# A change to a kernel

A Trainium2 kernel in raw Bass. Each change is traced through the code before it is run; then its result is given, and at the end why.

## The inputs

From the reference program:

~~~python
D_MODEL = 1024
BATCH = 1
SEQ = 256
DEPTH = 2
N_MIXERS = 2
NORM_EPS = 1e-6
GDN_K_HEADS = 8
GDN_V_HEADS = 16
GDN_HEAD_K = 128
GDN_HEAD_V = 128
GDN_CONV = 4
GDN_CHUNK = 64
GDN_QK = GDN_K_HEADS * GDN_HEAD_K
GDN_V = GDN_V_HEADS * GDN_HEAD_V
GDN_CONV_DIM = 2 * GDN_QK + GDN_V
GDN_PROJ = GDN_CONV_DIM + GDN_V + 2 * GDN_V_HEADS
SC_WIDTH = 2 * D_MODEL
SC_CONV = 3
SC_PROJ = 4 * SC_WIDTH
N_GDN_LAYERS = (DEPTH + 1) // 2
N_SC_LAYERS = DEPTH // 2
DEPTH_2 = 1
RET_HEADS = D_MODEL // 256
RET_QK_DIM = D_MODEL
RET_V_DIM = 2 * D_MODEL
RET_HEAD_QK = RET_QK_DIM // RET_HEADS
RET_HEAD_V = RET_V_DIM // RET_HEADS
RET_CHUNK = 128
ROPE_BASE = 10000.0
GN_EPS = 1e-5
CONV_DIM = D_MODEL
CONV_WIDTH = 31
LN_EPS = 1e-5
RMS_EPS = 1e-6
IN_SPLITS = (RET_QK_DIM, RET_QK_DIM, RET_V_DIM, RET_V_DIM, CONV_DIM, CONV_DIM, CONV_DIM, D_MODEL, D_MODEL)
IN_WIDTH = sum(IN_SPLITS)
_drawn_inputs = setup_inputs
def setup_inputs(seed=0):
    out = dict(first_inputs(seed))
    for name, value in second_inputs(seed + 1).items():
        if name != "x":
            out[name + "_2"] = value
    return out
def setup_inputs(seed=0):
    import zlib
    import numpy as np
    out = dict(_drawn_inputs(seed))
    spreads = {}
    factors = {'b_ada_2': 4.65,
     'pre_norm_g_2': 8.0,
     'conv_b_2': 23.637,
     'conv_ln_g_2': 8.0,
     'conv_ln_b_2': 42.948,
     'post_norm_g_2': 8.0}
    for name, (base, spread) in spreads.items():
        noise = np.random.default_rng([zlib.crc32(name.encode()), seed]).standard_normal(out[name].shape)
        drawn = base * np.exp(spread * noise) if base else spread * noise
        out[name] = __import__('jax').numpy.asarray(drawn.astype(out[name].dtype))
    for name, factor in factors.items():
        out[name] = (out[name] * factor).astype(out[name].dtype)
    return out
~~~

## The kernel

This version passes the check below. Parts that the changes do not touch are left out, as marked.

~~~python
import math
from contextlib import ExitStack
import numpy as np
import concourse.bass as bass
from concourse import mybir
F32 = mybir.dt.float32
F32R = mybir.dt.float32r
I32 = mybir.dt.int32
ACT = mybir.ActivationFunctionType
ALU = mybir.AluOpType
AX_X = mybir.AxisListType.X
P = 128
SEQ = 256
NT = SEQ // P
D = 1024
KT = D // P
# ... lines 17 to 24 left out
GQKV = 2 * GQK + GV
SCW = 2 * D
SCONV = 3
# ... lines 28 to 34 stand in the diff
NLEV = 7
# ... lines 36 to 45 stand in the diff
COUNT = dict(PHASES)
_g = 0
for _n, _c in PHASES:
    FIRST[_n] = _g
# ... lines 50 to 56 left out
V_PRE, V_PRE2, V_BADA, V_CB, V_LG, V_LB, V_C, V_SC = 0, 16, 24, 48, 56, 64, 72, 80
E_LEAST = 0.5 * math.log(RMS_EPS) - 0.1
G_ROW = 32
def build(nc, x_in, pre_norm_w, post_norm_w, gdn_w_in, gdn_conv_w, gdn_A_log, gdn_dt_bias, gdn_norm_w, gdn_w_out,
# ... lines 61 to 63 left out
    with ctx:
        def sem(name):
            return ctx.enter_context(nc.semaphore(name))
# ... lines 67 to 69 left out
        def at(name, offset, shape, dt=F32):
            return nc.alloc_sbuf_tensor_at(name, shape, dt, offset=offset)
# ... lines 72 to 81 left out
        K = 1024
# ... lines 83 to 88 left out
        hT_hi, hT_lo = at("hT_hi", o_hT, [P, KT, SEQ], F32R), at("hT_lo", o_hT + 8 * K, [P, KT, SEQ], F32R)
        yT_hi, yT_lo = at("yT_hi", o_yT, [P, 2 * KT, SEQ], F32R), at("yT_lo", o_yT + 16 * K, [P, 2 * KT, SEQ], F32R)
# ... lines 91 to 93 left out
        ident, ones = const[:, C_ID, :], const[:, C_ONE, :]
        o_row = room(4 * K)
        row = at("row", o_row, [P, D])
        nw_row = new("nw_row", [P, HD])
        par = new("par", [P, 4, P])
# ... lines 99 to 107 left out
        mod = new("mod", [P, 3 * KT])
        gain1, gain2 = new("gain1", [P, 2 * KT]), new("gain2", [P, KT])
        eps_r, eps_n = new("eps_r", [P, 1]), new("eps_n", [P, 1])
        warm = new("warm", [P, 3])
# ... lines 112 to 120 left out
        S = at("S", o_ar + 16 * K, [P, LIVE, NT, HG, P])
# ... lines 122 to 146 left out
        aP = at("aP", o_ar, [P, KT, CPAD + SEQ])
        cv = at("cv", o_ar + 9728, [P, KT, SEQ])
        o_q = o_ar + 9728 + 8 * K
        qkT = at("qkT", o_q, [P, 2 * KT, SEQ])
        vt = at("vt", o_q + 16 * K, [P, NT, 2 * D])
# ... lines 152 to 160 stand in the diff
        zc = at("zc", o_q, [P, KT, SEQ])
        gab = at("gab", o_q + 8 * K, [P, 2 * KT, SEQ])
        a2 = at("a2", o_q + 24 * K, [P, KT, SEQ])
        decay = at("decay", o_ada, [P, RH, 3 * P])
# ... lines 165 to 171 stand in the diff
            return psum[:, b, :].rearrange("p (a n) -> p a n", n=inner)
        raw_ready = [sem(f"raw_ready{s}") for s in range(RING)]
        hi_ready, lo_ready = sem("hi_ready"), sem("lo_ready")
        half_done = sem("half_done")
        bank_free = sem("bank_free")
# ... lines 177 to 182 left out
        row_loaded, decay_loaded, cleared, padded = (
            sem(n) for n in ("row_loaded", "decay_loaded", "cleared", "padded"))
        small_turned, small_ready = sem("small_turned"), sem("small_ready")
        pre_ss, pre_rstd, xn_ready = sem("pre_ss"), sem("pre_rstd"), sem("xn_ready")
        turned, hx_ready, hhi_ready, h_ready = (
            sem(n) for n in ("turned", "hx_ready", "hhi_ready", "h_ready"))
        y_ready, post_rstd = sem("y_ready"), sem("post_rstd")
        x_ready = sem("x_ready")
        out_done = sem("out_done")
        post_ss, post_std, pre_std, ln_rstd, o_std, gn_std = (
            sem(n) for n in ("post_ss", "post_std", "pre_std", "ln_rstd", "o_std", "gn_std"))
# ... lines 194 to 200 stand in the diff
        ba_hi_ready, ba_lo_ready, ba_done = sem("ba_hi_ready"), sem("ba_lo_ready"), sem("ba_done")
        beta_ready, gate_v, gate_a, g_ready = (
            sem(n) for n in ("beta_ready", "gate_v", "gate_a", "g_ready"))
# ... lines 204 to 224 left out
        yT_turned, yhi_ready, y_op_ready = sem("yT_turned"), sem("yhi_ready"), sem("y_op_ready")
# ... lines 226 to 229 left out
            sem(n) for n in ("glu_ready", "ang_step", "ang_ready", "trig_ready"))
        rp_step = sem("rp_step")
        sco_done, st_ready, ro_done, gn_step, gn_ready = (
# ... lines 233 to 240 stand in the diff
        qs_done, o1_ready, gn_rec, ln_mean = (
            sem(n) for n in ("qs_done", "o1_ready", "gn_rec", "ln_mean"))
        gate_diag, gate_row, row_mul = sem("gate_diag"), sem("gate_row"), sem("row_mul")
        block = ctx.enter_context(nc.Block())
        def loop(eng, n, step):
            if n == 1:
                step(0)
# ... lines 248 to 250 left out
        def half(ap, l, odd):
# ... lines 252 to 262 left out
        def _(sp):
            def cols(w, r0, c, n=CC):
                return w[r0:r0 + D, bass.ds(c, n)].rearrange("(k p) n -> p k n", p=P)
            def chunk(g, slot, src, wait=True):
                if wait:
                    sp.wait_ge(lo_ready, g * 2 - 2 * (RING - 1))
                sp.dma_start(raw[slot][:, :, :], src).then_inc(raw_ready[slot], 16)
            def phase(name, where, with_ada=False, start=0):
                g0 = FIRST[name]
                def step(i):
                    for j in range(4):
                        w, r0, c = where(i, j)
                        g = i * 4 + (g0 + j)
                        chunk(g, j, cols(w, r0, c))
                        if with_ada and j < ADA_SLOTS:
                            if not isinstance(i, int):
                                sp.wait_ge(ada_used, i * ADA_SLOTS + (j + 1 - ADA_SLOTS))
                            sp.dma_start(ada[j][:, :, :], cols(w_ada_2[0], 0, i * (ADA_SLOTS * P) + j * P, P)).then_inc(ada_ready[j], 16)
                if with_ada:
                    step(0)
                    start = 1
                if COUNT[name] // 4 - start > 1:
                    with sp.Fori(start, COUNT[name] // 4) as i:
                        step(i)
                else:
                    step(start)
# ... lines 289 to 309 left out
            for j in range(4):
                if j:
                    chunk(j, j, cols(gdn_w_in[0], 0, j * CC), wait=False)
            sp.wait_ge(padded, 1)
# ... lines 314 to 318 left out
            def two_halves(w):
                return lambda i, j: (w, j % 2 * D, i * 512 + j // 2 * CC)
# ... lines 321 to 324 left out
            sp.dma_start(row[:, :], post_norm_w[0:1, :].to_broadcast([P, D])).then_inc(row_loaded, 16)
            phase("gdn_out", two_halves(gdn_w_out[0]), start=1)
            sp.wait_ge(y_op_ready, KT)
            phase("sc_in", lambda i, j: (sc_w_in[0], 0, i * CC + (0, 2 * SCW, SCW, 3 * SCW)[j]), with_ada=True)
            sp.wait_ge(x_ready, NT)
            sp.dma_start(row[:, :], post_norm_w[1:2, :].to_broadcast([P, D])).then_inc(row_loaded, 16)
            sp.dma_start(decay[:, :, :], decays).then_inc(decay_loaded, 16)
            sp.dma_start(pos_i[:, :], positions_2.to_broadcast([P, SEQ])).then_inc(rope_loaded, 16)
            phase("sc_out", two_halves(sc_w_out[0]))
            win = w_in_2[0]
            o_k, o_v, o_zr, o_uv, o_ug, o_zc, o_g = 0, 2 * D, 4 * D, 6 * D, 7 * D, 8 * D, 9 * D
            phase("glu", lambda i, j: (win, 0, i * 512 + ((o_uv if j % 2 else o_ug) + j // 2 * CC)))
            sp.wait_ge(x_ready, 2 * NT)
            sp.dma_start(row[:, :], post_norm_g_2[0:1, :].to_broadcast([P, D])).then_inc(row_loaded, 16)
            phase("qk", lambda i, j: (win, 0, i * 1024 + (o_k + j * CC)))
            phase("v", lambda i, j: (win, 0, i * 1024 + (o_v + j * CC)))
# ... lines 341 to 348 stand in the diff
                    c = slice(q * D // OUT_PIECES, (q + 1) * D // OUT_PIECES)
                    sp.wait_ge(x_ready, 2 * NT + t * OUT_PIECES + q + 1)
# ... lines 351 to 354 left out
        def _(pe):
# ... lines 356 to 359 left out
            def chunk(i, g0, j, b, a_hi, a_lo, k0, channels, part, operand=None):
                o = bank(b)
                if part is None:
                    pe.wait_ge(bank_free, i * 4 + (g0 + j + 1))
                elif part == 0:
                    pe.wait_ge(bank_free, i * 4 + (g0 + j + 2))
                for h in range(2):
                    s = j % 2 * 2 + h
                    if operand is not None:
                        ready, before = operand
                        pe.wait_ge(ready, before + KT // 4 * (h + 1))
                    pe.wait_ge(lo_ready, i * 8 + (2 * (g0 + j) + h + 1))
                    for m in range(2):
                        mine = slice(m * P, (m + 1) * P)
                        for k in range(KH2):
                            ka = k0 + h * KH2 + k
                            first = m == 0 and h == 0 and k == 0 and part != 1
                            last = h == 1 and k == KH2 - 1 and part != 0
                            if channels:
                                mm = product(o[:, m, :], w_hi[s][:, k, mine], w_lo[s][:, k, mine], a_hi[:, ka, :], a_lo[:, ka, :], first, last)
                            else:
                                mm = product(o[:, m, :], a_hi[:, ka, mine], a_lo[:, ka, mine], w_hi[s][:, k, :], w_lo[s][:, k, :], first, last)
                    mm.then_inc(half_done, 1)
            def phase(name, a_hi, a_lo, channels, deep=False, operand=None, beside=None, loop_beside=None, begun=False):
                g0 = FIRST[name]
                if name in HANDED and ORDER[ORDER.index(name) - 1] in DEEP:
                    pe.wait_ge(bank_free, 4 + g0)
                if deep:
                    pe.wait_ge(*operand)
                def step(i, i_beside=None, start=0):
                    for j in range(start, 4):
# ... lines 391 to 397 stand in the diff
                            loop_beside(i_beside, j)
                if beside is not None:
                    for i in range(COUNT[name] // 4):
                        step(i)
                elif begun:
                    step(0, start=1)
                    loop(pe, COUNT[name] // 4 - 1, lambda i: step(i + 1))
                elif loop_beside is not None:
                    n = COUNT[name] // 4
                    with pe.Fori(0, n - KT // 4) as i:
                        step(i)
                    with pe.Fori(0, KT // 4) as i:
                        step(i + (n - KT // 4), i)
                else:
                    loop(pe, COUNT[name] // 4, step)
# ... lines 413 to 421 left out
            pe.transpose(psum[:, 7, 0:2 * KT], vecs[0:2 * KT, 1, :], ident[0:2 * KT, 0:2 * KT]).then_inc(small_turned, 1)
            pe.wait_ge(taps_loaded, 16)
            pe.transpose(psum[:, 3, 0:P], vecs[:, 0, :], ident).then_inc(small_turned, 1)
# ... lines 425 to 562 left out
            def turn_y(q):
                pe.wait_ge(og_ready, q + 1)
                for kp in (2 * q, 2 * q + 1):
                    if kp >= 4:
                        pe.wait_ge(y_op_ready, kp - 3)
# ... lines 568 to 583 left out
            pe.wait_ge(y_op_ready, 5)
            chunk(0, FIRST["gdn_out"], 0, 0, yT_hi, yT_lo, 0, False, 0)
            turn_y(NPAIR - 1)
            phase("gdn_out", yT_hi, yT_lo, False, deep=True, operand=(y_op_ready, KT // 2), begun=True)
            pre_norm(1)
            phase("sc_in", hT_hi, hT_lo, True, operand=(h_ready, KT // 2))
            phase("sc_out", yT_hi, yT_lo, False, deep=True, operand=(y_op_ready, KT + KT // 2))
            pe.wait_ge(ada_used, ADA_PIECES)
            for a in range(ADA_PIECES):
# ... lines 593 to 599 stand in the diff
                    pe.wait_ge(rp_step, 2 * RH)
                if c < RH:
                    b = psum[:, 4 + c, :]
                    for o, keys, queries in ((b[:, 0:SEQ], slice(0, P), slice(0, SEQ)), (b[:, SEQ:SEQ + P], slice(P, SEQ), slice(P, SEQ))):
                        for d in range(2):
                            mm = pe.matmul(o, qkT[:, KT + 2 * c + d, keys], qkT[:, 2 * c + d, queries], start=(d == 0), stop=(d == 1))
                    mm.then_inc(sco_done, 1)
            phase("v", hT_hi, hT_lo, False, beside=scores)
            def weighted_sums(c):
                h, t = c // NT, c % NT
                pe.wait_ge(st_ready, min(RH, c + 1))
                if c >= 4:
                    pe.wait_ge(gn_ready, c - 3)
                vh = slice(h * RDV, (h + 1) * RDV)
# ... lines 614 to 619 left out
            def turn_two(c):
                for kp in (2 * c, 2 * c + 1):
                    if kp == 0:
                        pe.wait_ge(rg_ready, NT * RH)
                    if kp >= 4:
                        pe.wait_ge(y_op_ready, 2 * KT + kp - 3)
                    for k in range(2):
                        for t in range(NT):
# ... lines 628 to 661 stand in the diff
            def split_hi(g0, i, j, h):
                if isinstance(i, int) and g0 + 4 * i + j >= CHUNKS:
                    return
                slot = j % RING
                if h == 0:
                    act.wait_ge(raw_ready[slot], i * 16 + 16 * ((g0 + j) // RING + 1))
                act.wait_ge(half_done, i * 8 + (2 * (g0 + j) + h + 1))
                act.activation(w_hi[j % 2 * 2 + h][:, :, :], raw[slot][:, h * KH2:(h + 1) * KH2, :], ACT.Copy).then_inc(hi_ready, 1)
# ... lines 670 to 672 left out
            def chunks(name, each=None, unroll=False):
                g0 = FIRST[name]
                def step(i):
                    for j in range(4):
                        split_ahead(g0, i, j)
                        if j == 0 and name in HANDED and READ_BY[name] == "act":
                            act.wait_ge(bank_free, 4 + g0)
                        if each is not None:
                            each(i, j, i * 8 + (2 * (g0 + j) + 6))
                if unroll:
                    for i in range(COUNT[name] // 4):
                        step(i)
                else:
                    loop(act, COUNT[name] // 4, step)
# ... lines 687 to 711 left out
            def y_squares(n, b, block):
                act.wait_ge(y_ready, block + (4 * n + 1))
                for t in range(NT):
                    i = act.activation(junk[:, t, bass.ds(block * CC, CC)], bank(b)[:, t, :], ACT.Square, scale=D ** -0.5, accum_out=yss[:, t, bass.ds(block, 1)])
                return i
# ... lines 717 to 724 left out
            def col(v):
                return lambda k: par[:, 1, v + k:v + k + 1]
# ... lines 727 to 730 left out
            def qkv_step(i):
                g0 = FIRST["qkv"]
# ... lines 733 to 881 left out
            def glu_each(i, j, done):
# ... lines 883 to 892 left out
            def channels_out(dst, func):
                def each(i, j, done):
                    act.wait_ge(half_done, done)
                    act.activation(dst[:, bass.ds(i * 8 + 2 * j, 2), :], bank(j), func).then_inc(bank_free, 1)
# ... lines 897 to 899 left out
            def group_norm(i, j, done):
                z_ret(i, j, done)
                if j % NT == NT - 1:
                    h = (4 * i + j) // NT
                    act.wait_ge(gn_step, 2 * NT * (h + 1))
                    if h:
                        act.wait_ge(gn_ready, NT * h)
                    act.activation(grs[:, :], gmv[:, :, 1], ACT.Sqrt, bias=eps_n[:, :]).then_inc(gn_std, 1)
                    act.wait_ge(gn_rec, 2 * (h + 1))
                    for t in range(NT):
                        n = NT * h + t
                        if h:
                            act.wait_ge(rg_ready, n - 1)
                        act.activation(og[t][:, :], psum[:, 4 + n % 4, :], ACT.Identity, scale=grs[:, t:t + 1], bias=gnm[:, t:t + 1]).then_inc(gn_ready, 1)
            chunks("zret", group_norm, unroll=True)
            z_conv = channels_out(zc, ACT.Silu)
            def turned_pairs(i, j, done):
                z_conv(i, j, done)
                if j == 1:
                    act.wait_ge(rg_ready, NT * RH)
                if j:
                    split_two(j - 1)
            def split_two(q):
                for kp in (2 * q, 2 * q + 1):
                    act.wait_ge(yT_turned, KT + kp + 1)
# ... lines 925 to 964 stand in the diff
        def _(pool):
            pool.memset(ba_raw[:, :, :], 0.0).then_inc(padded, 1)
# ... lines 967 to 983 left out
            for n in range(KT):
# ... lines 985 to 987 left out
                qk = qkvT[:, 2 * n:2 * n + 2, :]
                pool.tensor_tensor(sq[n % 2][:, :, :], qk, qk, ALU.mult).then_inc(sq_ready, 1)
            pool.wait_ge(small_loaded, SMALL)
            for c in range(COUNT["z"]):
                pool.wait_ge(bank_free, 4 + FIRST["z"] + c + 1)
# ... lines 993 to 1019 left out
            pool.wait_ge(lo_ready, 2 * FIRST["gdn_out"])
# ... lines 1021 to 1028 left out
            def ada_pieces(i):
                for j in range(ADA_SLOTS):
                    a = ada[j]
                    pool.wait_ge(ada_ready[j], i * 16 + 16)
                    c = par[:, 1, V_C:V_C + KT].rearrange("p (k n) -> p k n", n=1).to_broadcast([P, KT, P])
                    pool.tensor_tensor(a[:, :, :], a[:, :, :], c, ALU.mult).then_inc(ada_step, 1)
                    for q, n in enumerate((4, 2)):
                        pool.wait_ge(ada_step, i * (3 * ADA_SLOTS) + (3 * j + q + 1))
                        pool.tensor_tensor(a[:, 0:n, :], a[:, 0:n, :], a[:, n:2 * n, :], ALU.add).then_inc(ada_step, 1)
                    pool.wait_ge(ada_step, i * (3 * ADA_SLOTS) + (3 * j + 3))
# ... lines 1039 to 1083 stand in the diff
            pool.wait_ge(a2_ready, 3)
            pool.tensor_tensor(ln_sum[1][:, :, :], ln_sum[1][:, :, :], a2[:, 4:6, :], ALU.add).then_inc(ln_sum_step, 1)
        @block.vector
        def _(dve):
            def part_lo(o, whole, hi):
                return dve.tensor_tensor(o, whole, hi.bitcast(F32), ALU.subtract)
            def split_lo(g0, i, j, h):
# ... lines 1091 to 1093 left out
                dve.wait_ge(hi_ready, i * 8 + (2 * (g0 + j) + h + 1))
                part_lo(w_lo[s][:, :, :], raw[j % RING][:, h * KH2:(h + 1) * KH2, :], w_hi[s][:, :, :]).then_inc(lo_ready, 1)
            def chunks(name, each=None, unroll=False, before_last=None):
                g0 = FIRST[name]
                def step(i):
                    for j in range(4):
                        split_lo(g0, i, j + 1, 1)
                        split_lo(g0, i, j + 2, 0)
                        if j == 0 and name in HANDED and READ_BY[name] == "dve":
                            dve.wait_ge(bank_free, 4 + g0)
                        if each is not None:
                            each(i, j, i * 8 + (2 * (g0 + j) + 6))
                if unroll:
                    for i in range(COUNT[name] // 4):
                        step(i)
                elif before_last is not None:
                    loop(dve, COUNT[name] // 4 - 1, step)
                    before_last()
                    step(COUNT[name] // 4 - 1)
                else:
                    loop(dve, COUNT[name] // 4, step)
            def pre_norm(n, gain, shift=None, between=None):
# ... lines 1116 to 1127 left out
                for kp in range(KT // 2):
# ... lines 1129 to 1132 left out
                    if shift is not None:
                        pair = slice(2 * kp, 2 * kp + 2)
# ... lines 1135 to 1142 left out
            def y_block(n, b, block, columns):
                dve.wait_ge(row_loaded, 16 * (n + 1))
                w = row[:, columns].rearrange("p (a n) -> p a n", a=1).to_broadcast([P, NT, CC])
                dve.tensor_tensor(xn[:, :, columns], bank(b), w, ALU.mult).then_inc(y_ready, 1)
# ... lines 1147 to 1164 left out
            def col(v, k):
                return par[:, 1, v + k:v + k + 1]
# ... lines 1167 to 1181 left out
            def taps(i, j, done):
                g0 = FIRST["qkv"]
# ... lines 1184 to 1330 left out
            def turn_y(q):
                if q == 0:
                    dve.wait_ge(kdec_ready, NPAIR)
                for kp in (2 * q, 2 * q + 1):
                    pair = slice(2 * kp, 2 * kp + 2)
# ... lines 1336 to 1355 left out
            def sc_each(i, j, done):
# ... lines 1357 to 1377 left out
                if j == 3:
# ... lines 1379 to 1382 left out
                    pair = bass.ds(i * 2, 2)
# ... lines 1384 to 1421 left out
            chunks("sc_out", beside_sc_out, unroll=True)
            post_norm(1, "sc_out")
# ... lines 1424 to 1478 stand in the diff
            def group_norm(i, j, done):
                n = 4 * i + j
                h, t = n // NT, n % NT
                conv_share(6)
                dve.wait_ge(ro_done, n + 1)
                dve.bn_stats(gst[:, t, :], psum[:, 4 + n % 4, :]).then_inc(gn_step, 1)
# ... lines 1485 to 1488 left out
                if t == NT - 1:
                    dve.wait_ge(gn_std, h + 1)
# ... lines 1491 to 1567 stand in the diff
        "gdn_w_out", "sc_w_in", "sc_conv_w", "sc_w_out", "c_2", "positions_2", "w_ada_2", "b_ada_2", "pre_norm_g_2",
        "w_in_2", "conv_w_2", "conv_b_2", "conv_ln_g_2", "conv_ln_b_2", "w_ret_out_2", "w_conv_out_2", "w_out_2",
# ... lines 1570 to 1612 left out
~~~

## The check

Each version is built for the chip and then run in the instruction-level simulator with its race detector on. The run must end, and the outputs must be finite and agree with the reference within bounds. A version can fail by a data race, a semaphore race, a deadlock, NaN or inf, wrong values, a read of memory that it has not written, or a refusal by the build. The simulator fills memory that was never written with NaN and refuses most reads of bytes that still belong to an earlier tile.

## Change 1, to the kernel above

~~~diff
--- before.py
+++ after.py
@@ -28,7 +28,6 @@
 RH, RDK, RDV = 4, 256, 512
 CW = 31
 CPAD = CW - 1
-CONV_DVE = 5
 HG = 4
 NPAIR = VH // HG
 LIVE = 3
@@ -36,10 +35,11 @@
 CC = 256
 RING = 4
 PHASES = [("qkv", 16), ("z", 8), ("gdn_out", 8), ("sc_in", 32), ("sc_out", 8), ("glu", 8), ("qk", 8), ("v", 8),
-          ("zret", 8), ("zconv", 4), ("gates", 8), ("conv_out", 4), ("ret_out", 8), ("w_out", 4)]
+          ("zret", 8), ("zconv", 4), ("gates", 8), ("ret_out", 8), ("conv_out", 4), ("w_out", 4)]
 ORDER = [name for name, _ in PHASES]
 READ_BY = {name: "act" if name in ("z", "gdn_out", "sc_out", "v", "zret", "zconv", "gates", "w_out") else "dve" for name in ORDER}
 DEEP = ("gdn_out", "sc_out", "ret_out")
+FIRST_BANK = {"conv_out": 2, "w_out": 2}
 OUT_PIECES = 2
 HANDED = [name for before, name in zip(ORDER, ORDER[1:]) if READ_BY[name] != READ_BY[before]]
 FIRST = {}
@@ -152,9 +152,7 @@
         o_t = o_q + 32 * K
         st = at("st", o_t, [P, RH, 3 * P])
         glu, rp1, rp2 = (at(n, o_t + 2 * s * K, [P, 2, SEQ]) for s, n in enumerate(("glu", "rp1", "rp2")))
-        cvo = at("cvo", o_t + 6 * K, [P, SEQ])
         lnm = at("lnm", o_t + 7 * K, [P, 2, SEQ])
-        tapped = at("tapped", o_t + 7 * K, [P, 2, SEQ])
         cT_hi, cT_lo = at("cT_hi", o_ar, [P, KT, SEQ], F32R), at("cT_lo", o_q + 24 * K, [P, KT, SEQ], F32R)
         og = [at(f"og{t}", o_t + (9 + 2 * t) * K, [P, RDV]) for t in range(NT)]
         zr = at("zr", o_yT, [P, NT, 2 * D])
@@ -165,7 +163,7 @@
         trig = at("trig", o_ada + 6 * K, [P, 2, SEQ])
         pos_i = at("pos_i", o_ar + 28 * K, [P, SEQ], I32)
         ang, turn = at("ang", o_ar + 29 * K, [P, SEQ]), at("turn", o_ar + 30 * K, [P, 2, SEQ])
-        gdiag = at("gdiag", o_t, [P, KT, P])
+        gdiag = at("gdiag", o_q, [P, KT, P])
         ln_sum = [at(f"ln_sum{s}", o_t + (9 + 2 * s) * K, [P, 2, SEQ]) for s in range(2)]
         psum = ctx.enter_context(nc.psum_tensor("psum", [P, 8, 512], F32))
         def bank(b, inner=SEQ):
@@ -194,7 +192,6 @@
         taps_loaded = sem("taps_loaded")
         ident_loaded, gain_loaded, vb_act_ready, a_ready = (
             sem(n) for n in ("ident_loaded", "gain_loaded", "vb_act_ready", "a_ready"))
-        tapped_ready, cv_pool_step = sem("tapped_ready"), sem("cv_pool_step")
         lnss_ready, gk_ready, glast_ready, rows_step = (
             sem(n) for n in ("lnss_ready", "gk_ready", "glast_ready", "rows_step"))
         tap0, tap_step, qkv_ready = sem("tap0"), sem("tap_step"), sem("qkv_ready")
@@ -233,8 +230,8 @@
             sem(n) for n in ("sco_done", "st_ready", "ro_done", "gn_step", "gn_ready"))
         rg_ready = sem("rg_ready")
         ln_sum_step = sem("ln_sum_step")
-        cv_step, cv_ready, mean_done, xc_ready, a2_ready, var_done, ln_step = (
-            sem(n) for n in ("cv_step", "cv_ready", "mean_done", "xc_ready", "a2_ready", "var_done", "ln_step"))
+        cv_step, mean_done, xc_ready, a2_ready, var_done, ln_step = (
+            sem(n) for n in ("cv_step", "mean_done", "xc_ready", "a2_ready", "var_done", "ln_step"))
         lna_ready, lns_ready, lnz_ready = sem("lna_ready"), sem("lns_ready"), sem("lnz_ready")
         chi_ready, cop_ready, mg_ready, mhi_ready, mop_ready = (
             sem(n) for n in ("chi_ready", "cop_ready", "mg_ready", "mhi_ready", "mop_ready"))
@@ -341,8 +338,8 @@
             phase("zret", lambda i, j: (win, 0, i * 1024 + (o_zr + j * CC)))
             phase("zconv", lambda i, j: (win, 0, o_zc + j * CC))
             phase("gates", lambda i, j: (win, 0, i * 1024 + (o_g + j * CC)))
+            phase("ret_out", two_halves(w_ret_out_2[0]))
             phase("conv_out", lambda i, j: (w_conv_out_2[0], 0, j * CC))
-            phase("ret_out", two_halves(w_ret_out_2[0]))
             phase("w_out", lambda i, j: (w_out_2[0], 0, j * CC))
             for t in range(NT):
                 for q in range(OUT_PIECES):
@@ -391,7 +388,7 @@
                         if deep:
                             chunk(i, g0, j, j // 2, a_hi, a_lo, j % 2 * KT, channels, j % 2, operand if j == 1 else None)
                         else:
-                            chunk(i, g0, j, j, a_hi, a_lo, 0, channels, None, operand if j == 0 else None)
+                            chunk(i, g0, j, (FIRST_BANK.get(name, 0) + j) % 4, a_hi, a_lo, 0, channels, None, operand if j == 0 else None)
                         if beside is not None:
                             beside(4 * i + j)
                         if i_beside is not None:
@@ -593,7 +590,14 @@
                 mm = pe.matmul(psum[:, 3, a:a + 1], ada_sum[:, a, :], ones[:, 0:1], start=True, stop=True)
             mm.then_inc(mod_done, 1)
             pre_norm(2)
-            phase("glu", hT_hi, hT_lo, True, operand=(h_ready, KT))
+            def gate_rows(c):
+                if c == 4:
+                    pe.wait_ge(hhi_ready, 3 * (KT // 2))
+                    pe.wait_ge(gate_diag, 1)
+                    for k in range(KT):
+                        mm = pe.matmul(bank(4 + k // 4, P)[:, k % 4, :], ones, gdiag[:, k, :], start=True, stop=True)
+                    mm.then_inc(gate_row, 1)
+            phase("glu", hT_hi, hT_lo, True, operand=(h_ready, KT), beside=gate_rows)
             phase("qk", hT_hi, hT_lo, True)
             def scores(c):
                 if c == 0:
@@ -628,34 +632,25 @@
                             mm = pe.transpose(bank(4 + kp % 4, P)[:, 2 * k + t, :], vt[:, t, (2 * kp + k) * P:(2 * kp + k + 1) * P], ident)
                     mm.then_inc(yT_turned, 1)
             phase("zconv", hT_hi, hT_lo, True, beside=lambda c: turn_two(c - 1) if c else None)
+            phase("gates", hT_hi, hT_lo, True, beside=lambda c: turn_two(KT // 2 - 1) if c == 0 else None)
             def layer_norm(c):
-                if c == 0:
-                    turn_two(KT // 2 - 1)
-                if c == 1:
-                    pe.wait_ge(y_op_ready, 2 * KT + 6)
-                    pe.wait_ge(gate_diag, 1)
-                    for k in range(KT):
-                        mm = pe.matmul(bank(4 + k // 4, P)[:, k % 4, :], ones, gdiag[:, k, :], start=True, stop=True)
-                    mm.then_inc(gate_row, 1)
-                if c == 2:
-                    pe.wait_ge(y_op_ready, 3 * KT)
+                if c == 4:
                     pe.wait_ge(ln_sum_step, 2)
-                    pe.wait_ge(cv_pool_step, (CW + 1) * (KT - CONV_DVE))
-                    pe.wait_ge(cv_ready, CONV_DVE)
-                    rest = [ln_sum[0][:, 0, :], ln_sum[0][:, 1, :], cv[:, KT - 1, :], cv[:, CONV_DVE - 1, :]]
-                    for n, part in enumerate(rest):
-                        mm = pe.matmul(psum[:, 6, 0:SEQ], ones, part, start=(n == 0), stop=(n == len(rest) - 1))
+                    for e in range(2):
+                        mm = pe.matmul(psum[:, 6, 0:SEQ], ones, ln_sum[0][:, e, :], start=(e == 0), stop=False)
+                    pe.wait_ge(cv_step, CW * KT)
+                    for e in range(2):
+                        mm = pe.matmul(psum[:, 6, 0:SEQ], ones, cv[:, KT - 2 + e, :], start=False, stop=(e == 1))
                     mm.then_inc(mean_done, 1)
-                if c == 3:
+                if c == 5:
                     pe.wait_ge(a2_ready, KT // 2)
                     pe.wait_ge(ln_sum_step, 4)
                     rest = [a2[:, KT - 2, :], a2[:, KT - 1, :], ln_sum[1][:, 0, :], ln_sum[1][:, 1, :]]
                     for n, part in enumerate(rest):
                         mm = pe.matmul(psum[:, 7, 0:SEQ], ones, part, start=(n == 0), stop=(n == len(rest) - 1))
                     mm.then_inc(var_done, 1)
-            phase("gates", hT_hi, hT_lo, True, beside=layer_norm)
+            phase("ret_out", yT_hi, yT_lo, True, deep=True, operand=(y_op_ready, 2 * KT + KT // 2), beside=layer_norm)
             phase("conv_out", cT_hi, cT_lo, True, operand=(cop_ready, 0))
-            phase("ret_out", yT_hi, yT_lo, True, deep=True, operand=(y_op_ready, 2 * KT + KT // 2))
             phase("w_out", hT_hi, hT_lo, False, operand=(mop_ready, 0))
         @block.scalar
         def _(act):
@@ -925,40 +920,38 @@
                     act.activation(yT_hi[:, 2 * kp:2 * kp + 2, :], bank(4 + kp % 4), ACT.Copy).then_inc(yhi_ready, 1)
             chunks("zconv", turned_pairs, unroll=True)
             gates = channels_out(gab, ACT.Sigmoid)
+            def last_pairs(i, j, done):
+                gates(i, j, done)
+                if i == 0 and j == 0:
+                    split_two(KT // 2 - 1)
+            chunks("gates", last_pairs, unroll=True)
             def layer_norm(i, j, done):
-                gates(i, j, done)
                 c = 4 * i + j
-                if c == 0:
-                    split_two(KT // 2 - 1)
-                if c == 2:
+                if c == 5:
                     for q in range(KT // 2):
                         pair = slice(2 * q, 2 * q + 2)
                         act.wait_ge(xc_ready, q + 1)
                         act.activation(a2[:, pair, :], cv[:, pair, :], ACT.Square).then_inc(a2_ready, 1)
-                if c == 3:
                     act.wait_ge(var_done, 1)
                     act.activation(lnm[:, 1, :], psum[:, 7, 0:SEQ], ACT.Sqrt, scale=1.0 / D, bias=eps_n[:, :]).then_inc(ln_step, 1)
-                if c == 4:
+                if c == 6:
                     for n in range(KT):
                         act.wait_ge(lns_ready, n // 2 + 1)
                         act.activation(cv[:, n, :], cv[:, n, :], ACT.Silu, scale=par[:, 1, V_LG + n:V_LG + n + 1],
                                        bias=par[:, 1, V_LB + n:V_LB + n + 1]).then_inc(lna_ready, 1)
-                if c == 5:
+                if c == 7:
                     for q in range(KT // 2):
                         pair = slice(2 * q, 2 * q + 2)
                         act.wait_ge(lnz_ready, q + 1)
                         act.activation(cT_hi[:, pair, :], cv[:, pair, :], ACT.Copy).then_inc(chi_ready, 1)
-            chunks("gates", layer_norm, unroll=True)
-            chunks("conv_out")
+            chunks("ret_out", layer_norm, unroll=True)
+            act.activation(warm[:, 1:2], eps_r[:, :], ACT.Sqrt)
             def merged(i, j, done):
-                if j % 2:
-                    b = i * 2 + j // 2
-                    act.wait_ge(mg_ready, b + 1)
-                    act.activation(hT_hi[:, bass.ds(b * 2, 2), :], rp2[:, :, :], ACT.Copy).then_inc(mhi_ready, 1)
-            act.activation(warm[:, 1:2], eps_r[:, :], ACT.Sqrt)
-            chunks("ret_out", merged)
+                act.wait_ge(mg_ready, j + 1)
+                act.activation(hT_hi[:, 2 * j:2 * j + 2, :], rp2[:, :, :], ACT.Copy).then_inc(mhi_ready, 1)
+            chunks("conv_out", merged)
             def y_out(i, j, done):
-                y_squares(2, j, j).then_inc(bank_free, 1)
+                y_squares(2, (FIRST_BANK["w_out"] + j) % 4, j).then_inc(bank_free, 1)
             chunks("w_out", y_out)
             post_norm(2)
         @block.gpsimd
@@ -1039,45 +1032,17 @@
                     pool.tensor_tensor(ada_sum[:, bass.ds(i * ADA_SLOTS + j, 1), :], a[:, 0:1, :], a[:, 1:2, :], ALU.add).then_inc(ada_used, 1)
             pool.wait_ge(small_ready, 3)
             loop(pool, ADA_PIECES // ADA_SLOTS, ada_pieces)
-            def tap_product(n, j, tap):
-                w = par[:, 2:4, :].rearrange("p a n -> p (a n)")[:, bass.ds(tap * KT + n, 1)].to_broadcast([P, SEQ])
-                pool.tensor_tensor(tapped[:, j, :], aP[:, n, bass.ds(tap, SEQ)], w, ALU.mult).then_inc(tapped_ready, 1)
-            def first_tap(n):
-                q = n - CONV_DVE
-                pool.tensor_tensor(cv[:, n, :], aP[:, n, 0:SEQ], par[:, 2, n:n + 1].to_broadcast([P, SEQ]), ALU.mult).then_inc(cv_pool_step, 1)
-                pool.wait_ge(cv_pool_step, CW * q + q + 1)
-                pool.tensor_tensor(cv[:, n, :], cv[:, n, :], par[:, 1, V_CB + n:V_CB + n + 1].to_broadcast([P, SEQ]), ALU.add).then_inc(cv_pool_step, 1)
-            def pairs_of_taps(n, first, last):
-                q = n - CONV_DVE
-                with pool.Fori(first, last) as i:
-                    for j in range(2):
-                        tap_product(n, j, i * 2 + (1 + j))
-                    for j in range(2):
-                        pool.wait_ge(tapped_ready, i * 2 + (q * (CW - 1) + j + 1))
-                        pool.wait_ge(cv_pool_step, i * 2 + (q * (CW + 1) + 2 + j))
-                        pool.tensor_tensor(cv[:, n, :], cv[:, n, :], tapped[:, j, :], ALU.add).then_inc(cv_pool_step, 1)
-                    pool.wait_ge(cv_pool_step, i * 2 + (q * (CW + 1) + 4))
-            pool.wait_ge(padded, 2)
-            pool.wait_ge(bank_free, 4 + FIRST["qk"])
-            half_taps = (CW - 1) // 2
-            for n in range(CONV_DVE, KT - 1):
-                first_tap(n)
-                pairs_of_taps(n, 0, half_taps)
-            first_tap(KT - 1)
-            shares = [2 * h for h in range(RH + 1)]
-            for h in range(RH):
-                pairs_of_taps(KT - 1, shares[h], shares[h + 1])
-                for t in range(NT):
-                    n = NT * h + t
-                    pool.wait_ge(gn_ready, n + 1)
-                    vh = slice(h * RDV, (h + 1) * RDV)
-                    pool.tensor_tensor(vt[:, t, vh], og[t][:, :], zr[:, t, vh], ALU.mult).then_inc(rg_ready, 1)
-            pairs_of_taps(KT - 1, shares[RH], half_taps)
-            pool.wait_ge(cv_ready, 4)
+            for n in range(NT * RH):
+                h, t = n // NT, n % NT
+                pool.wait_ge(gn_ready, n + 1)
+                vh = slice(h * RDV, (h + 1) * RDV)
+                pool.tensor_tensor(vt[:, t, vh], og[t][:, :], zr[:, t, vh], ALU.mult).then_inc(rg_ready, 1)
+            pool.wait_ge(rg_ready, NT * RH)
+            pool.wait_ge(cv_step, CW * 4)
             pool.tensor_tensor(ln_sum[0][:, :, :], cv[:, 0:2, :], cv[:, 2:4, :], ALU.add).then_inc(ln_sum_step, 1)
             pool.wait_ge(ln_sum_step, 1)
-            pool.wait_ge(cv_pool_step, (CW + 1) * (KT - CONV_DVE))
-            pool.tensor_tensor(ln_sum[0][:, :, :], ln_sum[0][:, :, :], cv[:, 5:7, :], ALU.add).then_inc(ln_sum_step, 1)
+            pool.wait_ge(cv_step, CW * 6)
+            pool.tensor_tensor(ln_sum[0][:, :, :], ln_sum[0][:, :, :], cv[:, 4:6, :], ALU.add).then_inc(ln_sum_step, 1)
             pool.wait_ge(a2_ready, 2)
             pool.tensor_tensor(ln_sum[1][:, :, :], a2[:, 0:2, :], a2[:, 2:4, :], ALU.add).then_inc(ln_sum_step, 1)
             pool.wait_ge(ln_sum_step, 3)
@@ -1424,55 +1389,57 @@
             pre_norm(2, lambda k: gain2[:, k:k + 1], lambda k: mod[:, k:k + 1], between=shift_scale_gate)
             dve.memset(aP[:, :, 0:CPAD], 0.0).then_inc(padded, 1)
             def glu_each(i, j, done):
+                c = 4 * i + j
                 if j % 2:
                     dve.wait_ge(half_done, done)
                     dve.wait_ge(glu_ready, i * 2 + (j // 2 + 1))
                     dve.tensor_tensor(aP[:, bass.ds(i * 4 + j // 2 * 2, 2), CPAD:CPAD + SEQ], bank(j), (glu, rp1)[j // 2][:, :, :],
                                       ALU.mult).then_inc(bank_free, 2)
-            chunks("glu", glu_each)
+                if c == 2:
+                    for k in range(KT):
+                        d = dve.tensor_scalar(gdiag[:, k, :], ident, mod[:, 2 * KT + k:2 * KT + k + 1], None, ALU.mult)
+                    d.then_inc(gate_diag, 1)
+                if c == 6:
+                    dve.wait_ge(gate_row, 1)
+                    dve.wait_ge(row_loaded, 16 * 3)
+                    for s in range(2):
+                        half = slice(512 * s, 512 * (s + 1))
+                        dve.tensor_tensor(row[:, half], row[:, half], psum[:, 4 + s, :], ALU.mult).then_inc(row_mul, 1)
+            chunks("glu", glu_each, unroll=True)
             dve.wait_ge(trig_ready, 1)
+            def conv_op(pair, tap, e):
+                n, step = 2 * pair + e, 2 * CW * pair + 2 * tap + e
+                w = par[:, 2 + tap // 16, tap % 16 * KT + n:tap % 16 * KT + n + 1]
+                src = aP[:, n, tap:tap + SEQ]
+                if tap == 0:
+                    dve.tensor_scalar(cv[:, n, :], src, w, col(V_CB, n), ALU.mult, ALU.add).then_inc(cv_step, 1)
+                else:
+                    dve.wait_ge(cv_step, step - 1)
+                    dve.scalar_tensor_tensor(out=cv[:, n, :], in0=src, scalar=w, in1=cv[:, n, :], op0=ALU.mult, op1=ALU.add).then_inc(cv_step, 1)
+            conv_ops = [(pair, tap, e) for pair in range(KT // 2) for tap in range(CW) for e in range(2)]
+            def conv_share(n):
+                for _ in range(min(n, len(conv_ops))):
+                    conv_op(*conv_ops.pop(0))
             cos2, sin2 = (trig[:, s, :].rearrange("p (a n) -> p a n", a=1).to_broadcast([P, 2, SEQ]) for s in range(2))
             def rotate(i, j, done):
+                c = 4 * i + j
+                conv_share(3)
                 dve.wait_ge(half_done, done)
                 dve.tensor_tensor(rp1[:, :, :], bank(j), cos2, ALU.mult)
                 dve.tensor_tensor(rp2[:, :, :], bank(j), sin2, ALU.mult).then_inc(bank_free, 1)
-                dve.wait_ge(bank_free, i * 4 + (4 + FIRST["qk"] + j + 1))
-                dve.tensor_tensor(qkT[:, bass.ds(i * 8 + 2 * j, 1), :], rp1[:, 0:1, :], rp2[:, 1:2, :], ALU.subtract)
-                dve.tensor_tensor(qkT[:, bass.ds(i * 8 + (2 * j + 1), 1), :], rp2[:, 0:1, :], rp1[:, 1:2, :], ALU.add).then_inc(rp_step, 1)
-                dve.wait_ge(rp_step, i * 4 + (j + 1))
+                dve.wait_ge(bank_free, 4 + FIRST["qk"] + c + 1)
+                dve.tensor_tensor(qkT[:, 2 * c:2 * c + 1, :], rp1[:, 0:1, :], rp2[:, 1:2, :], ALU.subtract)
+                dve.tensor_tensor(qkT[:, 2 * c + 1:2 * c + 2, :], rp2[:, 0:1, :], rp1[:, 1:2, :], ALU.add).then_inc(rp_step, 1)
+                dve.wait_ge(rp_step, c + 1)
+            dve.wait_ge(padded, 2)
             dve.wait_ge(bank_free, 4 + FIRST["qk"])
-            chunks("qk", rotate)
-            def conv_op(n, tap):
-                def w(j):
-                    return par[:, 2 + j // 16, j % 16 * KT + n:j % 16 * KT + n + 1]
-                step = CW * n + tap
-                if 2 <= tap < CW:
-                    dve.wait_ge(cv_step, step - 1)
-                if tap == 1 and n:
-                    dve.wait_ge(cv_ready, n)
-                o = cvo[:, :] if tap % 2 else cv[:, n, :]
-                if tap < CW:
-                    src = aP[:, n, tap:tap + SEQ]
-                if tap == CW:
-                    dve.wait_ge(cv_step, step)
-                    dve.tensor_tensor(cv[:, n, :], cv[:, n, :], cvo[:, :], ALU.add).then_inc(cv_ready, 1)
-                elif tap == 0:
-                    dve.tensor_scalar(o, src, w(0), col(V_CB, n), ALU.mult, ALU.add).then_inc(cv_step, 1)
-                elif tap == 1:
-                    dve.tensor_scalar(o, src, w(1), None, ALU.mult).then_inc(cv_step, 1)
-                else:
-                    dve.scalar_tensor_tensor(out=o, in0=src, scalar=w(tap), in1=o, op0=ALU.mult, op1=ALU.add).then_inc(cv_step, 1)
-            conv_ops = [(n, tap) for n in range(CONV_DVE) for tap in range(CW + 1)]
-            def conv_share(n):
-                for _ in range(min(n, len(conv_ops))):
-                    conv_op(*conv_ops.pop(0))
+            chunks("qk", rotate, unroll=True)
             def decayed(i, j, done):
                 c = 4 * i + j
-                conv_share(8)
+                conv_share(7 if c < RH else 8)
                 if c < RH:
                     dve.wait_ge(sco_done, c + 1)
                     dve.tensor_tensor(st[:, c, :], psum[:, 4 + c, 0:3 * P], decay[:, c, :], ALU.mult).then_inc(st_ready, 1)
-            dve.wait_ge(padded, 2)
             dve.wait_ge(decay_loaded, 16)
             dve.wait_ge(bank_free, 4 + FIRST["v"])
             chunks("v", decayed, unroll=True)
@@ -1491,77 +1458,74 @@
                     dve.reciprocal(grs[:, :], grs[:, :]).then_inc(gn_rec, 1)
                     dve.wait_ge(gn_rec, 2 * h + 1)
                     dve.scalar_tensor_tensor(out=gnm[:, :], in0=gmv[:, :, 0], scalar=-1.0, in1=grs[:, :], op0=ALU.mult, op1=ALU.mult).then_inc(gn_rec, 1)
-                    conv_share(6)
             chunks("zret", group_norm, unroll=True)
             def turned_pairs(i, j, done):
+                conv_share(5 if j else 8)
                 if j:
                     split_two(j - 1)
             def split_two(q):
                 for kp in (2 * q, 2 * q + 1):
-                    conv_share(2)
                     pair = slice(2 * kp, 2 * kp + 2)
                     dve.wait_ge(yhi_ready, 2 * KT + kp + 1)
                     part_lo(yT_lo[:, pair, :], bank(4 + kp % 4), yT_hi[:, pair, :]).then_inc(y_op_ready, 1)
             chunks("zconv", turned_pairs, unroll=True)
             mean, inv = (lnm[:, s, :].rearrange("p (a n) -> p a n", a=1).to_broadcast([P, 2, SEQ]) for s in range(2))
             pairs = [slice(2 * q, 2 * q + 2) for q in range(KT // 2)]
+            def last_pairs(i, j, done):
+                c = 4 * i + j
+                conv_share(8 if c else 4)
+                if c == 0:
+                    split_two(KT // 2 - 1)
+            chunks("gates", last_pairs, unroll=True)
             def layer_norm(i, j, done):
                 c = 4 * i + j
-                if c == 0:
-                    split_two(KT // 2 - 1)
-                    for k in range(KT):
-                        i = dve.tensor_scalar(gdiag[:, k, :], ident, mod[:, 2 * KT + k:2 * KT + k + 1], None, ALU.mult)
-                    i.then_inc(gate_diag, 1)
-                if c == 1:
+                if c < 4:
+                    conv_share(9)
+                if c == 4:
                     conv_share(len(conv_ops))
-                if c == 2:
-                    dve.wait_ge(gate_row, 1)
-                    dve.wait_ge(row_loaded, 16 * 3)
-                    for s in range(2):
-                        half = slice(512 * s, 512 * (s + 1))
-                        dve.tensor_tensor(row[:, half], row[:, half], psum[:, 4 + s, :], ALU.mult).then_inc(row_mul, 1)
+                if c == 5:
                     dve.wait_ge(mean_done, 1)
                     dve.tensor_scalar(lnm[:, 0, :], psum[:, 6, 0:SEQ], 1.0 / D, None, ALU.mult).then_inc(ln_mean, 1)
                     dve.wait_ge(ln_mean, 1)
                     for pair in pairs:
                         dve.tensor_tensor(cv[:, pair, :], cv[:, pair, :], mean, ALU.subtract).then_inc(xc_ready, 1)
-                if c == 3:
+                if c == 6:
                     dve.wait_ge(ln_step, 1)
                     dve.reciprocal(lnm[:, 1, :], lnm[:, 1, :]).then_inc(ln_rstd, 1)
                     dve.wait_ge(ln_rstd, 1)
                     dve.wait_ge(xc_ready, KT // 2)
                     for pair in pairs:
                         dve.tensor_tensor(cv[:, pair, :], cv[:, pair, :], inv, ALU.mult).then_inc(lns_ready, 1)
-                if c == 4:
+                if c == 7:
                     for q, pair in enumerate(pairs):
                         dve.wait_ge(lna_ready, 2 * q + 2)
                         dve.tensor_tensor(cv[:, pair, :], cv[:, pair, :], zc[:, pair, :], ALU.mult).then_inc(lnz_ready, 1)
-                if c == 5:
+                if j % 2:
+                    dve.wait_ge(half_done, done)
+                    b = 2 * i + j // 2
+                    o = gab[:, 2 * b:2 * b + 2, :]
+                    dve.tensor_tensor(o, bank(j // 2), o, ALU.mult).then_inc(bank_free, 2)
+                if c == 7:
                     for q, pair in enumerate(pairs):
                         dve.wait_ge(chi_ready, q + 1)
                         part_lo(cT_lo[:, pair, :], cv[:, pair, :], cT_hi[:, pair, :]).then_inc(cop_ready, 1)
-            chunks("gates", layer_norm, unroll=True)
-            def conv_gated(i, j, done):
+            chunks("ret_out", layer_norm, unroll=True)
+            def merged(i, j, done):
+                pair = slice(2 * j, 2 * j + 2)
+                if j:
+                    dve.wait_ge(mop_ready, j)
                 dve.wait_ge(half_done, done)
-                o = gab[:, KT + 2 * j:KT + 2 * j + 2, :]
-                dve.tensor_tensor(o, bank(j), o, ALU.mult).then_inc(bank_free, 1)
-            chunks("conv_out", conv_gated)
-            def merged(i, j, done):
-                if j % 2:
-                    b = 2 * i + j // 2
-                    pair = slice(2 * b, 2 * b + 2)
-                    dve.wait_ge(half_done, done)
-                    dve.tensor_tensor(rp2[:, :, :], bank(j // 2), gab[:, pair, :], ALU.mult).then_inc(bank_free, 2)
-                    dve.wait_ge(bank_free, 4 + FIRST["ret_out"] + 2 * (b + 1))
-                    dve.tensor_tensor(rp2[:, :, :], rp2[:, :, :], gab[:, KT + 2 * b:KT + 2 * b + 2, :], ALU.add).then_inc(mg_ready, 1)
-                    dve.wait_ge(mg_ready, b + 1)
-                    dve.wait_ge(mhi_ready, b + 1)
-                    part_lo(hT_lo[:, pair, :], rp2[:, :, :], hT_hi[:, pair, :]).then_inc(mop_ready, 1)
-            chunks("ret_out", merged, unroll=True)
+                dve.tensor_tensor(rp2[:, :, :], bank((FIRST_BANK["conv_out"] + j) % 4), gab[:, KT + 2 * j:KT + 2 * j + 2, :], ALU.mult).then_inc(bank_free, 1)
+                dve.wait_ge(bank_free, 4 + FIRST["conv_out"] + j + 1)
+                dve.tensor_tensor(rp2[:, :, :], rp2[:, :, :], gab[:, pair, :], ALU.add).then_inc(mg_ready, 1)
+                dve.wait_ge(mg_ready, j + 1)
+                dve.wait_ge(mhi_ready, j + 1)
+                part_lo(hT_lo[:, pair, :], rp2[:, :, :], hT_hi[:, pair, :]).then_inc(mop_ready, 1)
+            chunks("conv_out", merged)
             dve.wait_ge(row_mul, 2)
             def y_out(i, j, done):
                 dve.wait_ge(half_done, done)
-                y_block(2, j, j, slice(j * CC, (j + 1) * CC))
+                y_block(2, (FIRST_BANK["w_out"] + j) % 4, j, slice(j * CC, (j + 1) * CC))
             chunks("w_out", y_out)
             post_norm(2, "w_out")
 _INS = ["x", "pre_norm_w", "post_norm_w", "gdn_w_in", "gdn_conv_w", "gdn_A_log", "gdn_dt_bias", "gdn_norm_w",
~~~

### Trace

1. Hunks in order.
- Constants: `CONV_DVE` goes; `PHASES` puts ret_out before conv_out; `FIRST_BANK` is new.
- Buffers: `cvo` and `tapped` go; `gdiag` moves from o_t to o_q.
- Semaphores: `tapped_ready`, `cv_pool_step`, `cv_ready` go.
- SP: the two weight phases swap.
- PE: rotated banks; `gate_rows` beside glu; the last transposes in gates; mean and variance beside ret_out at c=4, 5.
- Act: layer norm moves from gates to ret_out; `merged` moves to conv_out.
- Pool: the convolution share goes; gating and `ln_sum` stay.
- DVE: gate row in glu, all 248 taps as `conv_op`, layer norm and gating in ret_out, merging in conv_out.

2. Does `gdiag` at o_q meet live data? o_q is o_ar+17.5K, so it spans o_ar+17.5K to 21.5K. `pos_i`, `ang` and `turn` lie at 28K to 32K; `cv` ends at 17.5K. `qkT` shares the bytes, but the DVE first writes it in qk, after `dve.wait_ge(gate_row, 1)` at glu c=6, and gate_row follows the PE's reads. Earlier users of the arena are in left-out lines. The old place, o_t, would meet `glu` and `rp1`, which are live in glu; the new one does not.

3. Are banks 4 and 5 free at `gate_rows(4)`? The PE waits hhi_ready 12. Its glu operand (h_ready, 8) has also made chunk 0 wait for 10 and then 12, so all low parts exist. The next printed writer, `scores`, waits rp_step 8, which the DVE raises after its reads of `psum[:, 4 + s, :]`. The order holds on both sides.

4. Can the DVE's wait for row_loaded 48 in glu block the load? SP issues all eight glu chunks, waits x_ready 4, then starts the row DMA. The last glu chunk F+7 needs lo_ready 2F+8, halves that the DVE makes by c=3. x_ready 4 belongs to post_norm(1), before glu. At c=6 the DVE first splits chunk F+8, which SP issues after the row DMA; that chunk needs lo_ready 2F+10, also long met. At c=2 gate_diag needs no PE progress past chunk 2, and gate_row comes after chunk 4. No cycle arises.

5. Is `mod` settled when `gdiag` reads it at c=2? Its writer is left out. The DVE has by then waited half_done for chunk 1, which the PE reached after h_ready 12, raised by later DVE instructions. That chain orders it.

6. Tap counts. Shares: qk 8×3=24; v 28+32=60, making 84; zret 48, making 132; zconv 8+15=23, making 155; gates 4+56=60, making 215; ret_out c=0..3 offers 36 and takes the remaining 33. Total 248 = 31×8. For an op at `step`, the earlier write of that channel is at step−2, and `cv_step` ≥ step−1 covers it: first trip step 2 waits 1; pair 1, tap 1, e 0 is step 64 and waits 63; last is step 247, waiting 246. Before qk the DVE waits padded 2 and bank_free 4+FIRST["qk"], so `aP` is complete.

7. Pool sums. `CW * 4`=124 closes pairs 0 and 1, `CW * 6`=186 closes pair 2, and the PE's 248 closes channels 6 and 7. Channels 0 to 5 come through ln_sum[0], 6 and 7 directly: eight, once each. ln_sum lies over `og`; Pool waits rg_ready 8 first, and the last `og` write precedes gn_ready 8. The removed Pool waits guarded its taps and its two `ln_sum[0]` additions; for the additions the `cv_step` waits for `CW * 4` and `CW * 6` stand in. The gating still waits gn_ready, and Act's group norm raises that only after both token tiles of the head have passed gn_step, hence after the PE's reads of `vt`.

8. Banks. ret_out uses banks 0 and 1. conv_out chunk 0 uses bank 2 and waits bank_free FIRST+1; with the base of 4, and twos from the DVE, six ret chunks are consumed, and gates' bank 2 long before. Chunk 2 goes to bank 0 and needs at least 7, so 8; chunk 3 goes to bank 1 and needs 8. w_out chunk 0 is again bank 2 and needs conv chunk 0 consumed. DVE and Act use the same `(FIRST_BANK[...] + j) % 4`. ret_out stays in HANDED (Act to DVE), conv_out is DVE to DVE, w_out is handed to Act: bank_free increments of two engines stay separated by the `4 + g0` waits.

9. Banks 6 and 7 at ret_out c=4: last held transposes kp 6, 7. ret_out j=1 waits y_op_ready 22 then 24, so the DVE has finished them. The group open in bank 0 at c=4 sits in another bank, so a start flag in bank 6 leaves its bits alone, as the Trainium skill's PSUM page limits the zero region to one bank.

10. Deadlock across ret_out c=4..7? At c=4 the DVE makes lo 5.1 and 6.0, then consumes nothing. The PE does the mean after chunk 4; Pool's two sums need only DVE taps, done at c=3. Act c=5 splits hi 6.1 and 7.0; 7.0 needs PE half 5.0, after the mean. DVE c=5 splits those, takes mean_done, raises xc_ready. Act squares; the PE, after chunk 5 (lo ready), waits a2_ready 4 and ln_sum_step 4, then var_done; Act raises ln_step. At c=6, hi 8.0 needs PE half 6.0: its lo came at c=4 and its bank needs pair 1, consumed at c=3. Then reciprocal, lns, lna. At c=7, hi 8.1 and 9.0 need PE 6.1 and 7.0, available. lnz, the last gating, chi and cop follow. Every wait points backwards.

11. Overlays in the new order. `a2` lies over vt's second half: Act writes it after yT_turned was waited to its end in gates c=0. `gab` chunks 4 to 7 lie over vt's first half, written after that same wait. `cT_lo` replaces `a2` after var_done, which itself follows ln_sum_step 4. `cT_hi` replaces `aP` after all taps, through xc_ready. `lnm` no longer shares with `tapped`.

12. Merging. ret_out writes gab rows 2b, 2b+1 times the bank; conv chunk j gives rp2 = bank × gab[KT+2j..] + gab[2j..]: the same sum. rp2 is rewritten only after mop_ready j, which follows mhi_ready j, so both readers are done. The second rp2 op waits bank_free 4+FIRST+j+1, covering its own first op and all gab products. hT is overwritten after half_done of conv_out, past gates' reads. mop_ready reaches 4, and w_out waits 2 and 4. Act issues its splits before waiting mg_ready j+1, so the DVE at j can go on. Row is read after row_mul 2.

13. Operands: the convolution's `scalar_tensor_tensor` and `tensor_scalar` use SBUF columns of par, and the `tensor_scalar` for `gdiag` uses columns of `mod`; Pool touches no PSUM. No removed name is still used in the printed lines. No fault was found. The riskiest new access is the gate row in glu, with banks 4, 5 and `gdiag` inside qkT; `dve.wait_ge(gate_row, 1)` and the h_ready operand wait close it. The left-out arena users before glu remain the doubt. The forecast is a pass.

Verdict before the run: it passes the check (chance of passing: 86 in 100).

### Result

The version passed the check. It also gave the right result on a Trainium2 chip.

## Why change 1 passed

A near version failed with a data race:

~~~text
PsumBankConflict: PSUM bank conflict (core 0): PE WRITE(psum) and the earlier DVE READ(psum) both use PSUM bank 0, partitions 0-31, and nothing orders them: the earlier instruction is DVE instruction #1124 and engine PE is only synchronized with DVE instructions through #1123.
Prior Instruction I-10732 : DVE TensorTensor wait:S[half_done]>=258 out=[dt.float32@rp2_163_set:[[512, 128], [1, 512]]] in=[dt.float32@psum_set:[[4096, 128], [1, 512]], dt.float32@gab_171_set+3072:[[4096, 128], [1, 512]]] op=AluOpType.mult  update:S[bank_free]++1
[cut]
~~~

From that version to this one:

~~~diff
--- before.py
+++ after.py
@@ -40,5 +40,5 @@
 READ_BY = {name: "act" if name in ("z", "gdn_out", "sc_out", "v", "zret", "zconv", "gates", "w_out") else "dve" for name in ORDER}
 DEEP = ("gdn_out", "sc_out", "ret_out")
-FIRST_BANK = {"conv_out": 2}
+FIRST_BANK = {"conv_out": 2, "w_out": 2}
 OUT_PIECES = 2
 HANDED = [name for before, name in zip(ORDER, ORDER[1:]) if READ_BY[name] != READ_BY[before]]
@@ -952,5 +952,5 @@
             chunks("conv_out", merged)
             def y_out(i, j, done):
-                y_squares(2, j, j).then_inc(bank_free, 1)
+                y_squares(2, (FIRST_BANK["w_out"] + j) % 4, j).then_inc(bank_free, 1)
             chunks("w_out", y_out)
             post_norm(2)
@@ -1526,5 +1526,5 @@
             def y_out(i, j, done):
                 dve.wait_ge(half_done, done)
-                y_block(2, j, j, slice(j * CC, (j + 1) * CC))
+                y_block(2, (FIRST_BANK["w_out"] + j) % 4, j, slice(j * CC, (j + 1) * CC))
             chunks("w_out", y_out)
             post_norm(2, "w_out")
~~~

The place most easily broken is the handover of PSUM banks from conv_out to w_out. The old order put ret_out, a DEEP phase, before w_out, so `pe.wait_ge(bank_free, 4 + g0)` held the PE until every earlier bank was read. Now conv_out precedes w_out and that condition is false. What remains is `pe.wait_ge(bank_free, i * 4 + (g0 + j + 1))`.

With FIRST 124 for conv_out and 128 for w_out, w_out chunk 0 waits for 129, which is the base 4 plus 125 consumed chunks: conv_out chunk 0 has been read, and no more. conv_out's banks run 2, 3, 0, 1, so the freed bank is 2. `FIRST_BANK = {"conv_out": 2, "w_out": 2}` gives w_out the same order, so each of its chunks writes the bank whose release it awaits.

The near version left w_out at bank 0, still held by conv_out chunk 2. The message names that read: half_done 258 is 2·(124+2)+6, in bank 0. PE was synchronized through #1123 only, likely the split meeting its lo_ready wait of 257; mop_ready 2 covers only chunks 0 and 1. The rule, that nothing ordered two engines on one bank, is the message's; the PSUM page agrees. The counts come from the code.

The trace in hindsight. The forecast was right. Step 8 decided it: it matched w_out chunk 0 in bank 2 to "needs conv chunk 0 consumed", which is the pairing that the near version breaks. It did not note that the PE's full wait for w_out drops out with the new order.

One statement in step 8 is false: "ret_out stays in HANDED". In the old order ret_out followed conv_out, both read by dve, so it was not in the list; it joins now and conv_out leaves.

Step 5 (the writer of `mod`) and step 10 (Act's splits) rested partly on left-out lines, as did the doubt about earlier arena users in step 2. The simulator pass settles those for the checker; the chip's right result is reported separately.

To carry over. When phases that share PSUM banks are reordered, recheck which conditional full waits still apply, and match each chunk's bank to the chunk whose release its counting wait proves.
